# A change to a kernel

A Trainium2 kernel in Tile. Each change is traced through the code before it is run; then its result is given, and at the end why.

## The inputs

From the reference program:

~~~python
D_MODEL = 1024
BATCH = 1
SEQ = 512
DEPTH = 1
CTX_LEN = 256
GRID_W = 64
EPS = 1e-6
HG_HEADS = 4
HG_DK = 128
HG_DV = 128
HG_KDIM = HG_HEADS * HG_DK
HG_WIDTH = HG_HEADS * HG_DV
CHUNK = 32
HY_WIDTH = 512
HY_SHORT = 3
HY_EMB = 33
HY_FILTER_HIDDEN = 64
HY_FILTER_SCALE = 0.05
HY_DECAY_TARGET = 1e-2
HY_FAST_PCT = 0.3
HY_SLOW_PCT = 1.5
SPLIT_POINTS = (HG_KDIM, 2 * HG_KDIM, 3 * HG_KDIM, 3 * HG_KDIM + HG_WIDTH,
                3 * HG_KDIM + 2 * HG_WIDTH, 3 * HG_KDIM + 2 * HG_WIDTH + 3 * HY_WIDTH)
IN_WIDTH = 3 * HG_KDIM + 2 * HG_WIDTH + 3 * HY_WIDTH + 2 * D_MODEL
N_GROUPS = 4
EXPERTS_PER_GROUP = 8
TOP_K = 2
D_EXPERT = 512
kernel_name = "hybrid_hgrn2_hyena_hmoe_dit_block"
F32 = jnp.float32
~~~

## The kernel

This version passes the check below.

~~~python
import math
from contextlib import ExitStack
import concourse.bass as bass
import concourse.tile as tile
from concourse import mybir
from concourse.bass import ds
from concourse._compat import with_exitstack
F32 = mybir.dt.float32
F32R = mybir.dt.float32r
BF = mybir.dt.bfloat16
I32 = mybir.dt.int32
AF = mybir.ActivationFunctionType
OP = mybir.AluOpType
AX = mybir.AxisListType
P = 128
T = 512
NT = 4
TC = 256
D = 1024
KD = 8
H = 4
EPS = 1e-6
NE = 32
CAP = 64
NEXTRA = 15
NA = 19
NB = 23
NJ = 14
NU = 3
N8 = 9
TWO_PI_HI = 6.28125
TWO_PI_LO = 2.0 * math.pi - 6.28125
MAGIC = 12582912.0
C_ID, C_MF, C_MB, C_ONE, C_TRI, C_TOK, C_I8, C_I32, C_HALF, C_N = 0, 128, 256, 384, 512, 640, 644, 652, 684, 686
@with_exitstack
def kernel_body(ctx: ExitStack, tc: tile.TileContext, a, out, dbg=None):
    nc = tc.nc
    V, G = nc.vector, nc.gpsimd
    dbg = dbg or {}
    PSUM = bass.MemoryType.PSUM
    NOSYNC = mybir.DependencyInfo(mybir.DependencyClass.NoSync, mybir.DependencyReason.DATA)
    def dump(name, tile_ap, idx=None):
        if name in dbg:
            dst = dbg[name] if idx is None else dbg[name][idx]
            nc.sync.dma_start(dst, tile_ap)
    const = ctx.enter_context(tc.tile_pool(name="const", bufs=1))
    dram = ctx.enter_context(tc.tile_pool(name="dram", bufs=1, space=bass.MemoryType.DRAM))
    pp = ctx.enter_context(tc.tile_pool(name="pp", bufs=1, space=PSUM))
    base = ctx.enter_context(tc.tile_pool(name="base", bufs=1))
    mid = ctx.enter_context(tc.tile_pool(name="mid", bufs=1))
    front = ExitStack()
    fp = front.enter_context(tc.tile_pool(name="front", bufs=1))
    def ps_mm(shape=(P, 512)):
        return pp.tile(list(shape), F32, name="ps_mm", tag="mm", bufs=4)
    def ps_t(shape=(P, 512)):
        return pp.tile(list(shape), F32, name="ps_t", tag="t", bufs=4)
    def th(name, shape=(P, 512), dt=F32):
        return fp.tile(list(shape), dt, name=name, tag="h", bufs=NB)
    def tj(name, shape=(P, 512), dt=F32):
        return fp.tile(list(shape), dt, name=name, tag="j", bufs=NJ)
    def ta(name, shape=(P, 2, 512), dt=F32):
        return mid.tile(list(shape), dt, name=name, tag="a", bufs=NA)
    def unit(name, shape, dt=F32):
        return base.tile(list(shape), dt, name=name, tag="w8", bufs=NU)
    gate, users = [None], []
    def act(o, i, f, **kw):
        r = nc.scalar.activation(o, i, f, **kw)
        if f not in (AF.Copy, AF.Identity, AF.Square):
            users.append(r)
            if gate[0] is not None:
                tc.add_manual_dep(r.ins, gate[0].ins.name, NOSYNC, reason="activation table")
        return r
    def act_set(name):
        p = nc.scalar.preload_act_table_set(name)
        for r in users:
            tc.add_manual_dep(p.ins, r.ins.name, NOSYNC, reason="activation table")
        users.clear()
        gate[0] = p
    EXPLN, SIGM, SILU = "natural_log_exp_and_others", "sigmoid_and_others", "silu_and_others"
    def mm(o, l, r, start=True, stop=True):
        nc.tensor.matmul(o, l, r, start=start, stop=stop)
    def mm3(o, l, r, start, stop):
        mm(o, l[1], r[0], start, False)
        mm(o, l[0], r[1], False, False)
        mm(o, l[0], r[0], False, stop)
    def split(view, shape):
        hi = fp.tile(list(shape), F32R, name="wh", tag="wh", bufs=2)
        lo = fp.tile(list(shape), F32R, name="wl", tag="wl", bufs=2)
        act(hi, view, AF.Copy)
        V.tensor_sub(lo, view, hi)
        return hi, lo
    cst = const.tile([P, C_N], F32, name="cst")
    nc.sync.dma_start(cst, a["k_cst"])
    ident = cst[:, C_ID:C_ID + P]
    maskf = cst[:, C_MF:C_MF + P]
    maskb = cst[:, C_MB:C_MB + P]
    ones_m = cst[:, C_ONE:C_ONE + P]
    cT = const.tile([P, 2, KD], F32, name="cT")
    nc.scalar.dma_start(cT[:, 0, :], a["c"][0].rearrange("(p k) -> p k", k=KD))
    nc.scalar.dma_start(cT[:, 1, :], a["c_ctx"].rearrange("(p k) -> p k", k=KD))
    eps_t = const.tile([P, 1], F32, name="eps_t")
    V.memset(eps_t, EPS)
    zT = th("zT")
    nc.sync.dma_start(zT[0:33], a["k_z"])
    fw = const.tile([P, 2, 64], F32, name="fw")
    nc.scalar.dma_start(fw[0:33, 0], a["hy_filt_w1"][0])
    nc.scalar.dma_start(fw[0:64, 1], a["hy_filt_w2"][0])
    fcol = const.tile([P, 4], F32, name="fcol")
    for j, n in enumerate(("hy_filt_b1", "hy_filt_freq1", "hy_filt_b2", "hy_filt_freq2")):
        nc.scalar.dma_start(fcol[0:64, j:j + 1], a[n].rearrange("o h -> h o"))
    w3 = [th(f"w3{j}") for j in range(2)]
    for j in range(2):
        nc.scalar.dma_start(w3[j][0:64], a["hy_filt_w3"][0, :, j * 512:(j + 1) * 512])
    prow = th("prow", (P, P))
    V.memset(prow, 0.0)
    nc.scalar.dma_start(prow[0:36], a["hy_conv_w"][0].rearrange("w (n p) -> (w n) p", p=P))
    nc.scalar.dma_start(prow[36:48], a["hy_conv_b"][0].rearrange("(n p) -> n p", p=P))
    nc.scalar.dma_start(prow[48:52], a["hy_d"][0].rearrange("(n p) -> n p", p=P))
    nc.scalar.dma_start(prow[52:68], a["hgrn_lb"].rearrange("l d (h p) -> (l d h) p", p=P))
    nc.scalar.dma_start(prow[68:69], a["hgrn_norm_g"])
    n1c = const.tile([P, KD], F32, name="n1c")
    nc.scalar.dma_start(n1c, a["norm1_g"][0].rearrange("(p k) -> p k", k=KD))
    bcol = const.tile([P, 2, KD], F32, name="bcol")
    nc.scalar.dma_start(bcol, a["ada_b"][0, 0:2 * D].rearrange("(m p k) -> p m k", m=2, k=KD))
    prm = const.tile([P, P], F32, name="prm")
    pt = ps_t((P, P))
    nc.tensor.transpose(pt, prow, ident)
    V.tensor_copy(prm, pt)
    def cw(w, n):
        return prm[:, w * 12 + n:w * 12 + n + 1]
    def cb(n):
        return prm[:, 36 + n:37 + n]
    def hyd(n):
        return prm[:, 48 + n:49 + n]
    ng = prm[:, 68:69]
    xs_d = dram.tile([T, D], F32, name="xs_d")
    mrow_d = dram.tile([4, D], F32, name="mrow_d")
    tabf = [th(f"tabf{m}", (P, 2, 256)) for m in range(4)]
    for m in range(4):
        nc.sync.dma_start(tabf[m], a["k_tabf"][:, m])
    dec = [th(f"dec{m}") for m in range(4)]
    for m in range(4):
        nc.sync.dma_start(dec[m], a["k_dec"][m])
    xts = []
    for i in range(NT):
        x = ta("x", (P, D))
        nc.sync.dma_start(x, a["x"][0, i * P:(i + 1) * P, :])
        xts.append(x)
    cpos = th("cpos")
    nc.sync.dma_start(cpos, a["k_cpos"])
    rpos = [th("rpos") for i in range(NT)]
    for i in range(NT):
        nc.sync.dma_start(rpos[i], a["k_rpos"][i])
    ada_v = a["ada_w"][0].rearrange("(p k) n -> p k n", k=KD)
    w_in_v = a["w_in"][0].rearrange("(p k) n -> p k n", k=KD)
    def ada_rows(c0, ks, p):
        for k in ks:
            aw = unit("aw", (P, 2048))
            nc.sync.dma_start(aw, ada_v[:, k, c0:c0 + 2048])
            for j in range(4):
                mm(p[32 * j:32 * j + 32], ccs[:, k, :], aw[:, j * 512:(j + 1) * 512], k == 0, k == KD - 1)
    def columns2(c0, c1):
        w = unit("wi", (P, 2, KD, P))
        nc.sync.dma_start(w[:, 0], w_in_v[:, :, c0:c0 + P])
        nc.sync.dma_start(w[:, 1], w_in_v[:, :, c1:c1 + P])
        return w[:, 0], w[:, 1]
    def columns(c0):
        w = unit("wi", (P, KD, 256))
        nc.sync.dma_start(w, w_in_v[:, :, c0:c0 + 256])
        return w[:, :, 0:P], w[:, :, P:2 * P]
    ccs = const.tile([P, KD, 32], F32, name="ccs")
    V.memset(ccs, 0.0)
    act_set(SILU)
    for j in range(2):
        act(ccs[:, :, j], cT[:, j, :], AF.Silu)
    def sin_layer(ps, b, f, nm):
        x = th(nm + "a")[0:64]
        V.tensor_scalar(x, ps, fcol[0:64, b:b + 1], fcol[0:64, f:f + 1], op0=OP.add, op1=OP.mult)
        n = th(nm + "n")[0:64]
        V.tensor_scalar(n, x, 1.0 / (2.0 * math.pi), MAGIC, op0=OP.mult, op1=OP.add)
        V.tensor_scalar(n, n, MAGIC, None, op0=OP.subtract)
        V.scalar_tensor_tensor(x, n, -TWO_PI_HI, x, op0=OP.mult, op1=OP.add)
        V.scalar_tensor_tensor(x, n, -TWO_PI_LO, x, op0=OP.mult, op1=OP.add)
        V.tensor_scalar(x, x, 3.1415925, -3.1415925, op0=OP.min, op1=OP.max)
        s = th(nm + "s")[0:64]
        act(s, x, AF.Sin)
        return s
    pz = ps_t()
    mm(pz[0:64], fw[0:33, 0], zT[0:33])
    h1 = sin_layer(pz[0:64], 0, 1, "f1")
    pz = ps_t()
    mm(pz[0:64], fw[0:64, 1], h1)
    h2f = sin_layer(pz[0:64], 2, 3, "f2")
    act_set(EXPLN)
    def rstd_of(x, nm, junk, n=D):
        ss = const.tile([P, 1], F32, name=nm + "s", tag="st", bufs=8)
        act(junk, x, AF.Square, accum_out=ss)
        act(ss, ss, AF.Ln, scale=1.0 / n, bias=eps_t)
        r = const.tile([P, 1], F32, name=nm + "r", tag="st", bufs=8)
        act(r, ss, AF.Exp, scale=-0.5)
        return r
    for i, x in enumerate(xts):
        V.tensor_add(x[:, 0:512], x[:, 0:512], rpos[i])
        G.tensor_add(x[:, 512:1024], x[:, 512:1024], cpos)
        nc.scalar.dma_start(xs_d[i * P:(i + 1) * P, :], x)
        r = rstd_of(x, "x", th("junk", (P, D), BF))
        act(x, x, AF.Copy, scale=r)
    pada = ps_t()
    ada_rows(0, range(KD), pada)
    mr = th("mr")
    V.tensor_copy(mr, pada)
    pc = ps_t((P, KD, 2, 2))
    idv = ident.rearrange("p (x b) -> p x b", b=64)
    for k in range(KD):
        for hh in range(2):
            mm(pc[64 * hh:64 * hh + 64, k], mr[:, k::8], idv[:, :, 32 * hh:32 * hh + 2])
    mc = const.tile([P, KD, 2, 2], F32, name="mc")
    V.tensor_copy(mc, pc)
    gc = const.tile([P, 2, KD], F32, name="gc")
    sc = const.tile([P, 2, KD], F32, name="sc")
    for j in range(2):
        V.tensor_add(sc[:, j, :], mc[:, :, 0, j], bcol[:, 0, :])
        V.tensor_add(gc[:, j, :], mc[:, :, 1, j], bcol[:, 1, :])
        V.scalar_tensor_tensor(gc[:, j, :], gc[:, j, :], 1.0, n1c, op0=OP.add, op1=OP.mult)
    def norm_T(tiles, j, dst):
        n = len(tiles)
        for k in range(KD):
            p = (ps_mm if k % 2 and n == NT else ps_t)((P, n * P))
            for i, x in enumerate(tiles):
                nc.tensor.transpose(p[:, i * P:(i + 1) * P], x[:, k::8], ident)
            h = th("hraw", (P, n * P))
            V.tensor_scalar(h, p, gc[:, j, k:k + 1], sc[:, j, k:k + 1], op0=OP.mult, op1=OP.add)
            hi, lo = dst(k)
            act(hi, h, AF.Copy)
            (G if k % 2 else V).tensor_sub(lo, h, hi)
    hT = [ta("hT", dt=F32R) for k in range(KD)]
    norm_T(xts, 0, lambda k: (hT[k][:, 0], hT[k][:, 1]))
    hp, hm = [], []
    for m in range(4):
        f = th(f"hf{m}")
        b = th(f"hb{m}")
        for j, dst in ((0, f), (1, b)):
            ph = ps_t()
            mm(ph, h2f[:, m * P:(m + 1) * P], w3[j][0:64])
            V.tensor_mul(dst, ph, dec[m])
        if m == 0:
            V.memset(b[0:1], 0.0)
        s = th(f"hp{m}")
        G.tensor_add(s, f, b)
        G.tensor_sub(b, f, b)
        hp.append(s)
        hm.append(b)
    def dft(b, srcs_c, srcs_s, new):
        r = []
        for cs, src in ((0, srcs_c), (2, srcs_s)):
            p2 = []
            for par in range(2):
                p = ps_t()
                for aa in range(2):
                    mm(p, tabf[cs + par][:, aa, b * P:(b + 1) * P], src[par * 2 + aa], aa == 0, aa == 1)
                p2.append(p)
            o = th("dto")
            act(o, p2[1], AF.Copy)
            x, y = new()
            V.tensor_add(x, p2[0], o)
            if cs == 0:
                V.tensor_sub(y, p2[0], o)
            else:
                V.tensor_sub(y, o, p2[0])
            r += [x, y]
        return r
    def new_a():
        t = ta("spec")
        return t[:, 0], t[:, 1]
    kf = [dft(b, hp, hm, new_a) for b in range(2)]
    def proj(w, with_ctx=False):
        hi, lo = split(w, (P, KD, P))
        p = ps_mm()
        for k in range(KD):
            mm3(p, (hi[:, k], lo[:, k]), (hT[k][:, 0], hT[k][:, 1]), k == 0, k == KD - 1)
        if not with_ctx:
            return p
        q = ps_mm((P, TC))
        for k in range(KD):
            mm3(q, (hi[:, k], lo[:, k]), (hcT[k // 2][:, k % 2, 0], hcT[k // 2][:, k % 2, 1]), k == 0, k == KD - 1)
        return p, q
    def conv3(u, p, n):
        act(u, p, AF.Identity, scale=cw(1, n), bias=cb(n))
        V.scalar_tensor_tensor(u[:, 1:T], p[:, 0:T - 1], cw(0, n), u[:, 1:T], op0=OP.mult, op1=OP.add)
        V.scalar_tensor_tensor(u[:, 0:T - 1], p[:, 1:T], cw(2, n), u[:, 0:T - 1], op0=OP.mult, op1=OP.add)
    def norm_ctx():
        cts = []
        for i in range(2):
            x = ta("xc", (P, D))
            nc.scalar.dma_start(x, a["ctx"][0, i * P:(i + 1) * P, :])
            r = rstd_of(x, "x", th("junk", (P, D), BF))
            act(x, x, AF.Copy, scale=r)
            cts.append(x)
        hcT = [ta("hcT", (P, 2, 2, TC), F32R) for k in range(KD // 2)]
        norm_T(cts, 1, lambda k: (hcT[k // 2][:, k % 2, 0], hcT[k // 2][:, k % 2, 1]))
        return hcT
    ut2 = [ta("u") for j in range(2)]
    u = [ut2[j // 2][:, j % 2] for j in range(4)]
    for j in range(4):
        wv, w1 = columns2(2560 + P * j, 3072 + P * j)
        conv3(u[j], proj(wv), j)
        x1 = tj("x1")
        conv3(x1, proj(w1), 4 + j)
        G.tensor_mul(u[j], u[j], x1)
        if j == 0:
            hcT = norm_ctx()
        c0 = 2048 + 2048 * (j // 2)
        if j % 2 == 0:
            brow = tj("brow")
            G.memset(brow, 0.0)
            nc.scalar.dma_start(brow[0:128:32], a["ada_b"][0, c0:c0 + 2048].rearrange("(j n) -> j n", n=512))
            pada = ps_t()
        ada_rows(c0, range(4 * (j % 2), 4 * (j % 2) + 4), pada)
        if j % 2 == 1:
            mr = tj("mr")
            V.tensor_add(mr, pada, brow)
            nc.scalar.dma_start(mrow_d.rearrange("m (j n) -> (m j) n", n=512)[2 * j - 2:2 * j + 2], mr[0:128:32])
    ut = []
    for m in range(4):
        par, aa = divmod(m, 2)
        p = ps_t()
        for j in range(4):
            nc.tensor.transpose(p[:, j * P:(j + 1) * P], u[j][:, 256 * aa + par:256 * aa + 256:2], ident)
        x = th(f"ut{m}")
        act(x, p, AF.Copy)
        ut.append(x)
    Y = []
    for b in range(2):
        re0, re1, s0, s1 = dft(b, ut, ut, lambda: (th("dx"), th("dy")))
        kr0, kr1, ks0, ks1 = kf[b]
        pr = []
        for re, s, kr, ks in ((re0, s0, kr0, ks0), (re1, s1, kr1, ks1)):
            t = th("yt")
            V.tensor_mul(t, s, ks)
            yr = th("yr")
            V.tensor_mul(yr, re, kr)
            V.tensor_sub(yr, yr, t)
            G.tensor_mul(s, s, kr)
            V.tensor_mul(re, re, ks)
            V.tensor_add(re, re, s)
            pr.append((yr, re))
        (yr0, ys0), (yr1, ys1) = pr
        A, B, C, Dd = (th(f"Y{n}{b}") for n in range(4))
        V.tensor_add(A, yr0, yr1)
        V.tensor_sub(B, yr0, yr1)
        G.tensor_sub(C, ys0, ys1)
        G.tensor_add(Dd, ys0, ys1)
        Y.append((A, B, C, Dd))
    tabi = [th(f"tabi{m}", (P, 2, 256)) for m in range(4)]
    for m in range(4):
        nc.scalar.dma_start(tabi[m], a["k_tabi"][:, m])
    x02 = [ta("x0") for j in range(2)]
    x0 = [x02[j // 2][:, j % 2] for j in range(4)]
    for j in range(0, 4, 2):
        for n, w in enumerate(columns(3584 + P * j)):
            conv3(x0[j + n], proj(w), 8 + j + n)
    yb = []
    for j in range(4):
        p = ps_t((P, 2, 256))
        js = slice(j * P, (j + 1) * P)
        for par in range(2):
            n = 0
            for b in range(2):
                for y, tb in ((Y[b][par], par), (Y[b][2 + par], 2 + par)):
                    mm(p[:, par], y[:, js], tabi[tb][:, b, :], n == 0, n == 3)
                    n += 1
        t = th("ybt")
        V.scalar_tensor_tensor(t.rearrange("c (q r) -> c r q", r=2), u[j].rearrange("c (q r) -> c r q", r=2),
                               hyd(j), p, op0=OP.mult, op1=OP.add)
        V.tensor_mul(t, t, x0[j])
        dump("y_b", t, j)
        hl = ta("yb", dt=F32R)
        act(hl[:, 0], t, AF.Copy)
        G.tensor_sub(hl[:, 1], t, hl[:, 0])
        yb.append((hl[:, 0], hl[:, 1]))
    lbc = const.tile([P, 3, 8], F32, name="lbc")
    mx = const.tile([P, 8], F32, name="lbm")
    V.tensor_max(mx, prm[:, 52:60], prm[:, 60:68])
    e01 = const.tile([P, 2, 8], F32, name="lbe")
    V.tensor_sub(e01[:, 0], prm[:, 52:60], mx)
    V.tensor_sub(e01[:, 1], prm[:, 60:68], mx)
    act(e01, e01, AF.Exp)
    V.tensor_add(lbc[:, 2], e01[:, 0], e01[:, 1])
    V.reciprocal(lbc[:, 2], lbc[:, 2])
    V.tensor_mul(lbc[:, 0], e01[:, 0], lbc[:, 2])
    V.tensor_scalar(lbc[:, 1], lbc[:, 0], -1.0, 1.0, op0=OP.mult, op1=OP.add)
    def lb(d, h):
        return lbc[:, 0, d * 4 + h:d * 4 + h + 1]
    def oml(d, h):
        return lbc[:, 1, d * 4 + h:d * 4 + h + 1]
    smask = fp.tile([P, T + 32], F32, name="smask")
    V.memset(smask, 1.0)
    V.memset(smask[:, 0:T:32], 0.0)
    one_c = smask[:, 1:2]
    Z, ZC, VB, VC, Q, S = {}, {}, {}, {}, {}, {}
    def proj_head(h):
        ws = columns2(512 + P * h, 1024 + P * h)
        ZC[h] = tj("zc", (P, 2, TC))
        for d in range(2):
            p, q = proj(ws[d], True)
            Z[d, h] = tj("z")
            act(Z[d, h], p, AF.Copy)
            V.tensor_copy(ZC[h][:, d], q)
        wv, wq = columns2(1536 + P * h, P * h)
        p, q = proj(wv, True)
        vT = tj("vT")
        act(vT, p, AF.Copy)
        vcT = tj("vcT", (P, TC))
        V.tensor_copy(vcT, q)
        VB[h] = tj("vb", (P, 4, P))
        p = ps_mm((P, 4, P))
        for b in range(4):
            nc.tensor.transpose(p[:, b], vT[:, b * P:(b + 1) * P], ident)
        act(VB[h], p, AF.Copy)
        VC[h] = tj("vc", (P, 2, P))
        p = ps_mm((P, 2, P))
        for b in range(2):
            nc.tensor.transpose(p[:, b], vcT[:, b * P:(b + 1) * P], ident)
        V.tensor_copy(VC[h], p)
        p = proj(wq)
        Q[h] = tj("q")
        act(Q[h], p, AF.Copy)
    def sig_head(h):
        act_set(SIGM)
        sgc = th("sgc", (P, 2, TC))
        act(sgc, ZC[h], AF.Sigmoid)
        act(ZC[h], ZC[h], AF.Sigmoid, scale=-1.0)
        sg = []
        for d in range(2):
            sg.append(th("sg"))
            act(sg[d], Z[d, h], AF.Sigmoid)
            act(Z[d, h], Z[d, h], AF.Sigmoid, scale=-1.0)
        act_set(EXPLN)
        for d in range(2):
            act(sgc[:, d], sgc[:, d], AF.Ln, scale=oml(d, h), bias=lb(d, h))
            act(sg[d], sg[d], AF.Ln, scale=oml(d, h), bias=lb(d, h))
        return sgc, sg
    AT = [fp.tile([P, 4, P], F32, name=f"AT{i}") for i in range(2)]
    for x in AT:
        G.memset(x, 0.0)
    S2 = {}
    def ctx_state(d, h, lf):
        if d == 0:
            S2[h] = ta("S", (P, 2, 4, P))
        r = th("cr", (P, TC))
        if d == 0:
            V.memset(r[:, TC - 1:TC], 0.0)
            V.tensor_tensor_scan(r[:, 0:TC - 1][:, ::-1], one_c.to_broadcast([P, TC - 1]), lf[:, 1:TC][:, ::-1], 0.0,
                                 op0=OP.mult, op1=OP.add)
        else:
            V.memset(r[:, 0:1], 0.0)
            V.tensor_tensor_scan(r[:, 1:TC], one_c.to_broadcast([P, TC - 1]), lf[:, 0:TC - 1], 0.0,
                                 op0=OP.mult, op1=OP.add)
        act(r, r, AF.Exp)
        V.scalar_tensor_tensor(r, ZC[h][:, d], oml(d, h), r, op0=OP.mult, op1=OP.mult)
        p = ps_t((P, TC))
        for b in range(2):
            nc.tensor.transpose(p[:, b * P:(b + 1) * P], r[:, b * P:(b + 1) * P], ident)
        kt = th("ckt", (P, TC))
        act(kt, p, AF.Copy)
        s = S2[h][:, d]
        S[d, h] = s
        p = ps_t((P, P))
        for b in range(2):
            mm(p, kt[:, b * P:(b + 1) * P], VC[h][:, b], b == 0, b == 1)
        V.tensor_copy(s[:, 0 if d == 0 else 3, :], p)
    def r4(x):
        return x.rearrange("p (b l c) -> p b l c", l=4, c=32)
    def r16(x):
        return x.rearrange("p (j c) -> p j c", c=32)
    def gla(d, h, lf):
        kk, q = Z[d, h], Q[h]
        c = th("c")
        if d == 0:
            V.tensor_tensor_scan(c, smask[:, 0:T], lf, 0.0, op0=OP.mult, op1=OP.add)
            mid, end = 16, 31
        else:
            V.tensor_tensor_scan(c[:, ::-1], smask[:, 1:T + 1][:, ::-1], lf[:, ::-1], 0.0, op0=OP.mult, op1=OP.add)
            mid, end = 15, 0
        c16 = r16(c)
        Qp = th("Qp")
        V.tensor_sub(r16(Qp), c16, c16[:, :, mid:mid + 1].to_broadcast([P, 16, 32]))
        Ke = th("Ke")
        V.tensor_sub(r16(Ke), c16[:, :, end:end + 1].to_broadcast([P, 16, 32]), c16)
        E = const.tile([P, 4, 4], F32, name="E", tag="E", bufs=2)
        act(E, c[:, end::32].rearrange("p (b l) -> p b l", l=4), AF.Exp)
        Kp = th("Kp")
        act(Kp, Qp, AF.Exp, scale=-1.0)
        act(Qp, Qp, AF.Exp)
        act(Ke, Ke, AF.Exp)
        Qe = c
        act(Qe, c, AF.Exp)
        V.tensor_mul(Qp, Qp, q)
        V.scalar_tensor_tensor(Kp, kk, oml(d, h), Kp, op0=OP.mult, op1=OP.mult)
        V.tensor_mul(Qe, Qe, q)
        V.scalar_tensor_tensor(Ke, kk, oml(d, h), Ke, op0=OP.mult, op1=OP.mult)
        F = const.tile([P, 4, 16], F32, name="F", tag="F", bufs=2)
        G.memset(F, 1.0)
        G.tensor_copy(F[:, :, 1], E[:, :, 0])
        G.tensor_mul(F[:, :, 2], E[:, :, 0], E[:, :, 1])
        G.tensor_mul(F[:, :, 3], F[:, :, 2], E[:, :, 2])
        G.tensor_copy(F[:, :, 6], E[:, :, 3])
        G.tensor_mul(F[:, :, 5], E[:, :, 2], E[:, :, 3])
        G.tensor_mul(F[:, :, 4], F[:, :, 5], E[:, :, 1])
        G.tensor_mul(F[:, :, 8], F[:, :, 2], F[:, :, 5])
        e1, e2 = E[:, :, 1], E[:, :, 2]
        if d == 0:
            G.tensor_copy(F[:, :, 10], e1)
            G.tensor_mul(F[:, :, 11], e1, e2)
            G.tensor_copy(F[:, :, 13], e2)
            up, dn = F[:, :, 0:4], F[:, :, 4:8]
        else:
            G.tensor_mul(F[:, :, 9], e1, e2)
            G.tensor_copy(F[:, :, 10], e2)
            G.tensor_copy(F[:, :, 12], e1)
            up, dn = F[:, :, 4:8], F[:, :, 0:4]
        fa, fb = F[:, :, 9:12], F[:, :, 12:14]
        KU = th("KU")
        G.tensor_mul(r4(KU), r4(Ke), dn[:, :, :, None].to_broadcast([P, 4, 4, 32]))
        Za = th("Za")[:, 0:384].rearrange("p (b l c) -> p b l c", l=3, c=32)
        sa = slice(1, 4) if d == 0 else slice(0, 3)
        G.tensor_mul(Za, r4(Qe)[:, :, sa], fa[:, :, :, None].to_broadcast([P, 4, 3, 32]))
        Zb = th("Zb")[:, 0:256].rearrange("p (b l c) -> p b l c", l=2, c=32)
        sb = slice(2, 4) if d == 0 else slice(0, 2)
        G.tensor_mul(Zb, r4(Qe)[:, :, sb], fb[:, :, :, None].to_broadcast([P, 4, 2, 32]))
        Zi = th("Zi")
        G.tensor_mul(r4(Zi), r4(Qe), up[:, :, :, None].to_broadcast([P, 4, 4, 32]))
        bs = (0, 1, 2) if d == 0 else (3, 2, 1)
        pk = ps_t((P, 3, P))
        for n, b in enumerate(bs):
            nc.tensor.transpose(pk[:, n], KU[:, b * P:(b + 1) * P], ident)
        kut = th("kut")[:, 0:384].rearrange("p (b c) -> p b c", c=P)
        act(kut, pk, AF.Copy)
        pu = ps_t((P, 3, P))
        for n, b in enumerate(bs):
            mm(pu[:, n], kut[:, n], VB[h][:, b])
        s = S[d, h]
        for n, b in enumerate(bs):
            nb = b + 1 if d == 0 else b - 1
            V.scalar_tensor_tensor(s[:, nb], s[:, b], F[:, b, 8:9], pu[:, n], op0=OP.mult, op1=OP.add)
        ps = ps_t((P, 4, P))
        for b in range(4):
            for i in range(4):
                k = slice(b * P + 32 * i, b * P + 32 * i + 32)
                o = ps[32 * i:32 * i + 32, b]
                mm(o[:, 32 * i:32 * i + 32], Kp[:, k], Qp[:, k])
                if d == 0:
                    if i == 0:
                        mm(o[:, 32:128], Ke[:, k], Za[:, b])
                    elif i == 1:
                        mm(o[:, 64:128], Ke[:, k], Zb[:, b])
                    elif i == 2:
                        mm(o[:, 96:128], Ke[:, k], Qe[:, b * P + 96:b * P + 128])
                else:
                    if i == 3:
                        mm(o[:, 0:96], Ke[:, k], Za[:, b])
                    elif i == 2:
                        mm(o[:, 0:64], Ke[:, k], Zb[:, b])
                    elif i == 1:
                        mm(o[:, 0:32], Ke[:, k], Qe[:, b * P:b * P + 32])
        at = AT[d]
        for i in range(4):
            pr = slice(32 * i, 32 * i + 32)
            ts = slice(32 * i, P) if d == 0 else slice(0, 32 * i + 32)
            n = ts.stop - ts.start
            m = (maskf if d == 0 else maskb)[pr, ts]
            V.tensor_mul(at[pr, :, ts], ps[pr, :, ts], m[:, None, :].to_broadcast([32, 4, n]))
        return at, Zi
    def core(h, sgc, sg):
        for d in range(2):
            ctx_state(d, h, sgc[:, d])
        atf, zf = gla(0, h, sg[0])
        atb, zb = gla(1, h, sg[1])
        po = ps_t()
        for b in range(4):
            o = po[:, b * P:(b + 1) * P]
            v = VB[h][:, b]
            mm(o, v, atf[:, b], True, False)
            mm(o, v, atb[:, b], False, False)
            mm(o, S[0, h][:, b], zf[:, b * P:(b + 1) * P], False, False)
            mm(o, S[1, h][:, b], zb[:, b * P:(b + 1) * P], False, True)
        ot = th("ot")
        V.tensor_scalar(ot, po, ng, None, op0=OP.mult)
        sq = th("sq")
        act(sq, po, AF.Square)
        pm = ps_t()
        mm(pm, ones_m, sq)
        V.tensor_copy(sq, pm)
        return ot, sq
    def readout(ot, sq):
        act(sq, sq, AF.Ln, bias=eps_t)
        act(sq, sq, AF.Exp, scale=-0.5)
        V.tensor_mul(ot, ot, sq)
        return ot
    O = {}
    late = None
    proj_head(0)
    for h in range(4):
        r = sig_head(h)
        if late is not None:
            O[h - 1] = readout(*late)
        late = core(h, *r)
        if h < 3:
            proj_head(h + 1)
    wp_v = [a[n][0].rearrange("(k p) n -> p k n", p=P) for n in ("w_proj_a", "w_proj_b")]
    def branch_cols(j, c0):
        w = unit("wp", (P, 4, 512))
        nc.sync.dma_start(w, wp_v[j][:, :, c0:c0 + 512])
        return [w[:, :, i * P:(i + 1) * P] for i in range(4)]
    def branch(w, y):
        hi, lo = split(w, (P, 4, P))
        p = ps_mm()
        for k in range(4):
            mm3(p, (hi[:, k], lo[:, k]), y[k], k == 0, k == 3)
        return p
    gr = []
    for c in range(2):
        for w in columns(2048 + 256 * c):
            x = tj("g")
            act(x, proj(w), AF.Copy)
            gr.append(x)
    gb, pb = [], []
    for n in range(8):
        if n % 4 == 0:
            wb = branch_cols(1, n * P)
        x = tj("pb")
        V.tensor_copy(x, branch(wb[n % 4], yb))
        pb.append(x)
        if n % 2 == 0:
            wg = columns(5120 + n * P)
        x = tj("gb")
        act(x, proj(wg[n % 2]), AF.Copy)
        gb.append(x)
    O[3] = readout(*late)
    act_set(SIGM)
    ya = []
    for h in range(4):
        s = th("sgg")
        act(s, gr[h], AF.Sigmoid)
        G.tensor_mul(s, s, gr[h])
        V.tensor_mul(s, s, O[h])
        dump("y_a", s, h)
        hl = ta("ya", dt=F32R)
        act(hl[:, 0], s, AF.Copy)
        G.tensor_sub(hl[:, 1], s, hl[:, 0])
        ya.append((hl[:, 0], hl[:, 1]))
    mix = []
    for n in range(8):
        if n % 2 == 0:
            wg = columns(4096 + n * P)
        if n % 4 == 0:
            wa = branch_cols(0, n * P)
        act(gb[n], gb[n], AF.Sigmoid)
        G.tensor_mul(gb[n], gb[n], pb[n])
        e = tj("ga")
        act(e, proj(wg[n % 2]), AF.Sigmoid)
        V.tensor_mul(e, e, branch(wa[n % 4], ya))
        G.tensor_add(e, e, gb[n])
        dump("mixed", e, n)
        hl = ta("mix", dt=F32R)
        act(hl[:, 0], e, AF.Copy)
        V.tensor_sub(hl[:, 1], e, hl[:, 0])
        mix.append((hl[:, 0], hl[:, 1]))
    act_set(EXPLN)
    front.close()
    post = ctx.enter_context(tc.tile_pool(name="post", bufs=1, reuse_waits="tile"))
    def pt_(name, shape, tag=None, bufs=1, dt=F32):
        return post.tile(list(shape), dt, name=name, tag=tag or name, bufs=bufs)
    def unit2(name, shape, dt=F32):
        return post.tile(list(shape), dt, name=name, tag="v8", bufs=N8)
    rows_v = [mrow_d[m:m + 1, :].to_broadcast([P, D]) for m in range(4)]
    bcu = [unit2("bcu", (P, 2, D)) for j in range(2)]
    gt1, n2b, s2b, g2b = bcu[0][:, 0], bcu[0][:, 1], bcu[1][:, 0], bcu[1][:, 1]
    nc.scalar.dma_start(gt1, rows_v[0])
    nc.scalar.dma_start(s2b, rows_v[1])
    nc.scalar.dma_start(g2b, rows_v[2])
    nc.scalar.dma_start(n2b, a["norm2_g"].to_broadcast([P, D]))
    V.scalar_tensor_tensor(g2b, g2b, 1.0, n2b, op0=OP.add, op1=OP.mult)
    wr = pt_("wr", (P, KD, 36))
    nc.scalar.dma_start(wr[:, :, 0:4], a["moe_router_g_w"][0].rearrange("(p k) g -> p k g", k=KD))
    for g in range(4):
        nc.scalar.dma_start(wr[:, :, 4 + 8 * g:12 + 8 * g], a["moe_router_e_w"][0, g].rearrange("(p k) e -> p k e", k=KD))
    rb = pt_("rb", (P, 36))
    nc.scalar.dma_start(rb[:, 0:4], a["moe_router_g_b"].to_broadcast([P, 4]))
    nc.scalar.dma_start(rb[:, 4:36], a["moe_router_e_b"].rearrange("o g e -> o (g e)").to_broadcast([P, 32]))
    w_out_v = a["w_out"][0].rearrange("(k p) d -> p k d", p=P)
    def out_half(hf):
        r = []
        for kk in range(2):
            w = unit("wo", (P, 4, 512))
            nc.sync.dma_start(w, w_out_v[:, 4 * kk:4 * kk + 4, hf * 512:(hf + 1) * 512])
            for k in range(4):
                if hf == 0:
                    hl = ta("wo", dt=F32R)
                elif k % 2 == 0:
                    hl2 = unit2("wo", (P, 2, 2, 512), F32R)
                    hl = hl2[:, 0]
                else:
                    hl = hl2[:, 1]
                act(hl[:, 0], w[:, k], AF.Copy)
                V.tensor_sub(hl[:, 1], w[:, k], hl[:, 0])
                r.append((hl[:, 0], hl[:, 1]))
        return r
    xacc = []
    for i in range(NT):
        x = ta("xacc", (P, D))
        nc.scalar.dma_start(x, xs_d[i * P:(i + 1) * P, :])
        xacc.append(x)
    def out_proj(i, hf, wo):
        p = ps_mm()
        for k in range(KD):
            mm3(p, tuple(m[:, i * P:(i + 1) * P] for m in mix[k]), wo[k], k == 0, k == KD - 1)
        hs = slice(hf * 512, (hf + 1) * 512)
        t = pt_("wt", (P, 512), "hid", 2)
        V.tensor_mul(t, p, gt1[:, hs])
        G.tensor_add(xacc[i][:, hs], xacc[i][:, hs], t)
    wo = out_half(0)
    for i in range(NT):
        out_proj(i, 0, wo)
    wo = out_half(1)
    L = pt_("L", (P, NT, 36))
    hh2 = []
    for i in range(NT):
        out_proj(i, 1, wo)
        x = xacc[i]
        h = ta("h2", (P, D))
        hh2.append(h)
        dump("x_new", x, i)
        r = rstd_of(x, "x", h)
        V.scalar_tensor_tensor(h, x, r, g2b, op0=OP.mult, op1=OP.mult)
        V.tensor_add(h, h, s2b)
        dump("h2", h, i)
        hT2 = ta("hT2", (P, KD, P))
        for k in range(0, KD, 4):
            p = ps_t((P, 4, P))
            for j in range(4):
                nc.tensor.transpose(p[:, j], h[:, k + j::8], ident)
            act(hT2[:, k:k + 4], p, AF.Copy)
        p = ps_t((P, 36))
        for k in range(KD):
            mm(p, hT2[:, k], wr[:, k], k == 0, k == KD - 1)
        V.tensor_add(L[:, i], p, rb)
    dump("L", L)
    gt2 = ta("gt2", (P, D))
    nc.scalar.dma_start(gt2, rows_v[3])
    i8 = cst[:, C_I8:C_I8 + 8]
    i32 = cst[:, C_I32:C_I32 + 32]
    def rt(name, shape, dt=F32):
        return pt_(name, [P] + list(shape), dt=dt)
    tri_b = rt("tri_b", (P,), BF)
    V.tensor_copy(tri_b, cst[:, C_TRI:C_TRI + P])
    one_b = rt("one_b", (P,), BF)
    V.memset(one_b, 1.0)
    iota = rt("iota", (T,))
    G.iota(iota, pattern=[[1, T]], base=1, channel_multiplier=0, allow_small_or_imprecise_dtypes=True)
    def first_max(x, n, nm):
        m = rt(nm + "m", (NT,))
        V.tensor_reduce(m, x, axis=AX.X, op=OP.max)
        v = rt(nm + "v", (NT, n))
        V.tensor_tensor(v, x, m[:, :, None].to_broadcast([P, NT, n]), op=OP.is_ge)
        V.scalar_tensor_tensor(v, v, -8.0, i8[:, None, 0:n].to_broadcast([P, NT, n]), op0=OP.mult, op1=OP.add)
        mi = rt(nm + "i", (NT,))
        V.tensor_reduce(mi, v, axis=AX.X, op=OP.min)
        oh = rt(nm + "o", (NT, n))
        V.tensor_tensor(oh, v, mi[:, :, None].to_broadcast([P, NT, n]), op=OP.is_equal)
        return oh, m
    ohg, gm = first_max(L[:, :, 0:4], 4, "rg")
    le = L[:, :, 4:36].rearrange("p t (g e) -> p t g e", g=4)
    prod = rt("prod", (NT, 4, 8))
    V.tensor_tensor(prod, le, ohg[:, :, :, None].to_broadcast([P, NT, 4, 8]), op=OP.mult)
    el = rt("el", (NT, 8))
    V.tensor_reduce(el, prod.rearrange("p t g e -> p t e g"), axis=AX.X, op=OP.add)
    oh1, m1 = first_max(el, 8, "r1")
    el2 = rt("el2", (NT, 8))
    V.scalar_tensor_tensor(el2, oh1, -1e30, el, op0=OP.mult, op1=OP.add)
    oh2, m2 = first_max(el2, 8, "r2")
    A2 = rt("A2", (NT, 4, 8), BF)
    A1 = rt("A1", (NT, 4, 8), BF)
    A = rt("A", (NT, NE), BF)
    ohgb = ohg[:, :, :, None].to_broadcast([P, NT, 4, 8])
    V.tensor_tensor(A1, ohgb, oh1[:, :, None, :].to_broadcast([P, NT, 4, 8]), op=OP.mult)
    V.tensor_tensor(A2, ohgb, oh2[:, :, None, :].to_broadcast([P, NT, 4, 8]), op=OP.mult)
    A1f, A2f = (x.rearrange("p t g e -> p t (g e)") for x in (A1, A2))
    V.tensor_add(A, A1f, A2f)
    pre = rt("pre", (NT + 1, NE), BF)
    V.memset(pre[:, 0], 0.0)
    for i in range(NT):
        V.tensor_add(pre[:, i + 1], pre[:, i], A[:, i])
    pq = ps_t((P, NT + 1, NE))
    mm(pq[:, 0:NT], tri_b, A, True, False)
    mm(pq[:, 0:NT], one_b, pre[:, 0:NT], False, True)
    mm(pq[:, NT], one_b, pre[:, NT], True, True)
    place = rt("place", (NT, NE))
    V.scalar_tensor_tensor(place, pq[:, 0:NT], 1.0, A, op0=OP.add, op1=OP.mult)
    cnt = rt("cnt", (NE,))
    V.tensor_copy(cnt, pq[:, NT])
    eg = rt("eg", (NT, 4))
    V.tensor_tensor(eg, L[:, :, 0:4], gm[:, :, None].to_broadcast([P, NT, 4]), op=OP.subtract)
    act(eg, eg, AF.Exp)
    ptop = rt("ptop", (NT,))
    V.tensor_reduce(ptop, eg, axis=AX.X, op=OP.add)
    V.reciprocal(ptop, ptop)
    W = rt("W", (2, NT))
    V.tensor_sub(W[:, 1], m2, m1)
    act(W[:, 1], W[:, 1], AF.Exp)
    V.tensor_scalar(W[:, 0], W[:, 1], 1.0, None, op0=OP.add)
    V.reciprocal(W[:, 0], W[:, 0])
    V.tensor_mul(W[:, 0], W[:, 0], ptop)
    V.tensor_mul(W[:, 1], W[:, 0], W[:, 1])
    aux = rt("aux", (NT, NE, 2))
    V.tensor_copy(aux[:, :, :, 0], cst[:, C_TOK:C_TOK + 4][:, :, None].to_broadcast([P, NT, NE]))
    t1 = rt("wt1", (NT, NE))
    V.tensor_tensor(t1, A1f, W[:, 0][:, :, None].to_broadcast([P, NT, NE]), op=OP.mult)
    t2 = rt("wt2", (NT, NE))
    V.tensor_tensor(t2, A2f, W[:, 1][:, :, None].to_broadcast([P, NT, NE]), op=OP.mult)
    V.tensor_add(aux[:, :, :, 1], t1, t2)
    xo = rt("xo", (3, NE))
    V.tensor_scalar(xo[:, 0], cnt, float(CAP), None, op0=OP.is_gt)
    for m in range(2, T // CAP):
        V.scalar_tensor_tensor(xo[:, 0], cnt, float(m * CAP), xo[:, 0], op0=OP.is_gt, op1=OP.add)
    V.tensor_tensor_scan(xo[:, 2], one_b[:, 0:NE], xo[:, 0], 0.0, op0=OP.mult, op1=OP.add)
    V.tensor_sub(xo[:, 1], xo[:, 2], xo[:, 0])
    act_set(SILU)
    wsrc = [a["moe_w_gate"][0].rearrange("g j (p k) f -> (g j) p k f", k=8),
            a["moe_w_up"][0].rearrange("g j (p k) f -> (g j) p k f", k=8),
            a["moe_w_down"][0].rearrange("g j (p k) d -> (g j) p k d", k=4)]
    wd_k = a["moe_w_down"][0].rearrange("g j (k p) d -> (g j) p k d", p=P)
    ring = [0]
    def load(u, e):
        r = []
        for half in range(2):
            k = 4 if u < 2 else 2
            new = unit if ring[0] % (NU + N8) < NU else unit2
            ring[0] += 1
            w = new("ew", (P, k, 2048 // k))
            ks = slice(k * half, k * half + k)
            if isinstance(e, int):
                nc.sync.dma_start(w, wsrc[u][e][:, ks])
            else:
                src = wd_k if u == 2 else wsrc[u]
                nc.sync.dma_start(w, src[ds(e, 1)].rearrange("o p k f -> (o p) k f")[:, ks])
            r.append(w)
        return r
    def one_hot(pl, n):
        oh = pt_("oh", (P, NT, 2, CAP), "oh", 2)
        V.tensor_tensor(oh[:, :, 0:n], iota[:, None, None, 0:CAP].to_broadcast([P, NT, n, CAP]),
                        pl[:, :, :, None].to_broadcast([P, NT, n, CAP]), op=OP.is_equal)
        return oh
    def slot_info(oh, sel, auxs):
        p = ps_t((P, 2))
        for hh in range(2):
            for i in range(NT):
                mm(p[64 * hh:64 * hh + 64], oh[:, i, sel[hh]], auxs[hh][:, i, :], i == 0, i == NT - 1)
        si = pt_("si", (P, 4), "si", 2)
        V.tensor_copy(si[:, 0:2], p)
        return si
    def spread(si, half=None):
        o = pt_("ohw", (P, T), "ohw", 2, F32R)
        if half is None:
            V.tensor_scalar(o, iota, si[:, 0:1], None, op0=OP.is_equal)
        else:
            V.tensor_scalar(o, iota, si[:, 0:1], half, op0=OP.is_equal, op1=OP.mult)
        return o
    def gather(oh, n):
        xg = ta("xg", (P, KD, P))
        for k in range(0, KD, 4):
            p = ps_t((P, 4, P))
            for j in range(4):
                for i in range(NT):
                    mm(p[:, j, 0:n * CAP], hh2[i][:, k + j::8], oh[:, i, 0:n].rearrange("p a b -> p (a b)"),
                       i == 0, i == NT - 1)
            if k == 0:
                act(xg[:, k:k + 4, 0:n * CAP], p[:, :, 0:n * CAP], AF.Copy)
            else:
                V.tensor_copy(xg[:, k:k + 4, 0:n * CAP], p[:, :, 0:n * CAP])
        return xg
    def pair(j):
        es = (2 * j, 2 * j + 1)
        oh = one_hot(place[:, :, 2 * j:2 * j + 2], 2)
        xg = gather(oh, 2)
        si = slot_info(oh, (0, 1), [aux[:, :, e] for e in es])
        ow = spread(si)
        gu = []
        for u in range(2):
            w = [load(u, e) for e in es]
            p = ps_mm()
            for k in range(KD):
                for hh in range(2):
                    mm(p[64 * hh:64 * hh + 64], xg[:, k, 64 * hh:64 * hh + 64], w[hh][k // 4][:, k % 4],
                       k == 0, k == KD - 1)
            gu.append(p)
        hd = pt_("hd", (P, 512), "hid", 2)
        act(hd, gu[0], AF.Silu)
        V.tensor_mul(hd, hd, gu[1])
        p = ps_t((P, 4, P))
        for k in range(4):
            nc.tensor.transpose(p[:, k], hd[:, k::4], ident)
        hT = pt_("hT", (P, 4, P), "hT", 2)
        act(hT, p, AF.Copy)
        w = [load(2, e) for e in es]
        py = [ps_mm() for hf in range(2)]
        for k in range(4):
            for hf in range(2):
                for hh in range(2):
                    mm(py[hf][64 * hh:64 * hh + 64], hT[:, k, 64 * hh:64 * hh + 64],
                       w[hh][k // 2][:, k % 2, hf * 512:(hf + 1) * 512], k == 0, k == 3)
        yf, yh, yl = ta("y"), ta("yh", dt=F32R), ta("yl", dt=F32R)
        for hf in range(2):
            V.scalar_tensor_tensor(yf[:, hf], py[hf], si[:, 1:2], gt2[:, hf * 512:(hf + 1) * 512],
                                   op0=OP.mult, op1=OP.mult)
            act(yh[:, hf], yf[:, hf], AF.Copy)
            G.tensor_sub(yl[:, hf], yf[:, hf], yh[:, hf])
        for i in range(NT):
            for hf in range(2):
                p = ps_t()
                mm(p, ow[:, i * P:(i + 1) * P], yl[:, hf], True, False)
                mm(p, ow[:, i * P:(i + 1) * P], yh[:, hf], False, True)
                xs = xacc[i][:, hf * 512:(hf + 1) * 512]
                V.tensor_add(xs, xs, p)
    def extra(n):
        q = pt_("q", (P, 3, NE), "xq", 1)
        V.tensor_scalar(q[:, 0], xo[:, 1], n, None, op0=OP.is_le)
        V.scalar_tensor_tensor(q[:, 0], xo[:, 2], n, q[:, 0], op0=OP.is_gt, op1=OP.mult)
        s = pt_("s", (P, 4), "xs", 1)
        V.scalar_tensor_tensor(q[:, 1], q[:, 0], 1.0, i32, op0=OP.mult, op1=OP.mult, accum_out=s[:, 0:1])
        V.tensor_scalar(q[:, 1], xo[:, 1], n, -1.0, op0=OP.subtract, op1=OP.add)
        V.scalar_tensor_tensor(q[:, 2], q[:, 1], float(CAP), q[:, 0], op0=OP.mult, op1=OP.mult, accum_out=s[:, 1:2])
        ei = pt_("ei", (P, 1), "ei", 1, I32)
        V.tensor_copy(ei, s[:, 0:1])
        e = nc.values_load(ei[0:1, 0:1], engines=[mybir.EngineType.SP], min_val=0, max_val=NE - 1)
        t = pt_("t", (P, NT, NE), "xt", 1)
        au = pt_("au", (P, NT, 2), "xau", 1)
        pl = pt_("pl", (P, NT, 1), "xpl", 1)
        qb = q[:, 0][:, None, :].to_broadcast([P, NT, NE])
        V.tensor_copy(au[:, :, 0], aux[:, :, 0, 0])
        V.tensor_tensor(t, aux[:, :, :, 1], qb, op=OP.mult)
        V.tensor_reduce(au[:, :, 1], t, axis=AX.X, op=OP.add)
        V.tensor_tensor(t, place, qb, op=OP.mult)
        V.tensor_reduce(pl[:, :, 0], t, axis=AX.X, op=OP.add)
        V.tensor_scalar(pl, pl, s[:, 1:2], None, op0=OP.add)
        oh = one_hot(pl, 1)
        xg = gather(oh, 1)
        si = slot_info(oh, (0, 0), [au, au])
        ow = [spread(si, cst[:, C_HALF + hf:C_HALF + hf + 1]) for hf in range(2)]
        gu = []
        for u in range(2):
            w = load(u, e)
            p = ps_mm((P, 256))
            for k in range(KD):
                for hh in range(2):
                    mm(p[64 * hh:64 * hh + 64], xg[:, k, 0:CAP], w[k // 4][:, k % 4, 256 * hh:256 * hh + 256],
                       k == 0, k == KD - 1)
            gu.append(p)
        hd = pt_("hd", (P, 256), "hid", 2)
        act(hd, gu[0], AF.Silu)
        V.tensor_mul(hd, hd, gu[1])
        p = ps_t((P, 2, 2, CAP))
        for k in range(2):
            nc.tensor.transpose(p[:, k], hd[:, k * P:(k + 1) * P], ident)
        hT = pt_("hT", (P, 2, 2, CAP), "hT", 2)
        act(hT, p, AF.Copy)
        w = load(2, e)
        py = ps_mm()
        for k in range(4):
            for hf in range(2):
                mm(py[64 * hf:64 * hf + 64], hT[:, k % 2, k // 2], w[k // 2][:, k % 2, hf * 512:(hf + 1) * 512],
                   k == 0, k == 3)
        yf, yh, yl = ta("y"), ta("yh", dt=F32R), ta("yl", dt=F32R)
        y = yf[:, 0]
        for hf in range(2):
            r = slice(64 * hf, 64 * hf + 64)
            V.scalar_tensor_tensor(y[r], py[r], si[r, 1:2], gt2[r, hf * 512:(hf + 1) * 512], op0=OP.mult, op1=OP.mult)
        act(yh[:, 0], y, AF.Copy)
        G.tensor_sub(yl[:, 0], y, yh[:, 0])
        for i in range(NT):
            for hf in range(2):
                p = ps_t()
                mm(p, ow[hf][:, i * P:(i + 1) * P], yl[:, 0], True, False)
                mm(p, ow[hf][:, i * P:(i + 1) * P], yh[:, 0], False, True)
                xs = xacc[i][:, hf * 512:(hf + 1) * 512]
                V.tensor_add(xs, xs, p)
    nx = rt("nx", (1,))
    V.memset(nx, 0.0)
    for j in range(NE // 2):
        pair(j)
        if j == 7:
            extra(nx)
    nxi = rt("nxi", (1,), I32)
    V.tensor_copy(nxi, xo[:, 2, NE - 1:NE])
    rv = nc.values_load(nxi[0:1, 0:1], min_val=0, max_val=NEXTRA)
    with tc.If(rv > 1):
        with tc.For_i(1, NEXTRA + 1, 1):
            V.tensor_scalar(nx, nx, 1.0, None, op0=OP.add)
            extra(nx)
    fg = ta("fg", (P, D))
    nc.scalar.dma_start(fg, a["final_norm_g"][None, :].to_broadcast([P, D]))
    act_set(EXPLN)
    for i in range(NT):
        o = hh2[i]
        r = rstd_of(xacc[i], "f", o)
        V.scalar_tensor_tensor(o, xacc[i], r, fg, op0=OP.mult, op1=OP.mult)
        nc.sync.dma_start(out[0, i * P:(i + 1) * P], o)
_INS = ['x', 'c', 'ctx', 'c_ctx', 'ada_w', 'ada_b', 'norm1_g', 'norm2_g', 'w_in', 'hgrn_lb', 'hgrn_norm_g',
        'hy_conv_w', 'hy_conv_b', 'hy_filt_w1', 'hy_filt_b1', 'hy_filt_freq1', 'hy_filt_w2', 'hy_filt_b2',
        'hy_filt_freq2', 'hy_filt_w3', 'hy_d', 'w_proj_a', 'w_proj_b', 'w_out', 'moe_router_g_w',
        'moe_router_g_b', 'moe_router_e_w', 'moe_router_e_b', 'moe_w_gate', 'moe_w_up', 'moe_w_down',
        'final_norm_g']
def constants():
    import numpy as np
    f = np.float32
    p = np.arange(P)
    cst = np.zeros((P, C_N), f)
    cst[:, C_ID:C_ID + P] = np.eye(P)
    cst[:, C_MF:C_MF + P] = p[:, None] <= p[None, :]
    cst[:, C_MB:C_MB + P] = p[:, None] >= p[None, :]
    cst[:, C_ONE:C_ONE + P] = 1.0 / P
    cst[:, C_TRI:C_TRI + P] = p[:, None] < p[None, :]
    cst[:, C_TOK:C_TOK + 4] = np.arange(4)[None, :] * P + p[:, None] + 1
    cst[:, C_I32:C_I32 + 32] = np.arange(32)[None, :]
    cst[:, C_HALF] = p < 64
    cst[:, C_HALF + 1] = p >= 64
    cst[:, C_I8:C_I8 + 8] = np.arange(8)[None, :]
    q = D // 4
    om = (f(1.0) / np.power(f(10000.0), np.arange(q, dtype=f) / f(q), dtype=f)).astype(f)
    def emb(n):
        g = (np.arange(n, dtype=f)[:, None] * om[None, :]).astype(np.float64)
        return np.concatenate([np.sin(g), np.cos(g)], axis=1).astype(f)
    t = np.arange(T)
    rpos = emb(T // 64)[t // 64].reshape(NT, P, 512)
    cpos = emb(64)[p % 64]
    order = np.concatenate([2 * np.arange(256), 2 * np.arange(256) + 1])
    tl = np.linspace(0.0, 1.0, T, dtype=f)
    bands = 16
    ang = ((f(2.0 * math.pi) * np.arange(T, dtype=f) / f(T))[:, None]
           * np.linspace(1e-4, bands - 1, bands, dtype=f)[None, :]).astype(np.float64)
    z = np.concatenate([tl[:, None], np.cos(ang), -np.sin(ang)], axis=1).astype(f)
    z = np.ascontiguousarray(z[order].T)
    dl = np.abs(np.linspace(math.log(1e-2) / 1.5, math.log(1e-2) / 0.3, 512, dtype=f))
    dec = np.exp((-tl[:, None] * dl[None, :]).astype(np.float64)).astype(f)[order].reshape(4, P, 512)
    fr = (2 * np.arange(256) + 1)[:, None]
    te = 2 * np.arange(256)[None, :]
    th = [((fr * (te + s)) % 2048) * (np.pi / 1024.0) for s in (0, 1)]
    mats = [np.cos(th[0]), np.cos(th[1]), np.sin(th[0]), np.sin(th[1])]
    tabf = np.stack([m.T.reshape(2, P, 256).transpose(1, 0, 2) for m in mats], axis=1).astype(f)
    tabi = np.stack([(m / 512.0).reshape(2, P, 256).transpose(1, 0, 2) for m in mats], axis=1).astype(f)
    return {k: np.ascontiguousarray(v) for k, v in
            dict(k_cst=cst, k_rpos=rpos, k_cpos=cpos, k_z=z, k_dec=dec, k_tabf=tabf, k_tabi=tabi).items()}
def build(nc, inputs, dbg_shapes=None):
    import numpy as _np
    arrays, aps = {}, {}
    for name in _INS:
        arrays[f"in_{name}_dram"] = _np.ascontiguousarray(inputs[name])
    for name, v in constants().items():
        arrays[f"in_{name}_dram"] = v
    for key, v in arrays.items():
        aps[key[3:-5]] = nc.dram_tensor(key, v.shape, mybir.dt.from_np(v.dtype), kind="ExternalInput").ap()
    out = nc.dram_tensor("out_0_dram", (1, T, D), F32, kind="ExternalOutput").ap()
    dbg = {k: nc.dram_tensor(f"dbg_{k}", s, F32, kind="ExternalOutput").ap() for k, s in (dbg_shapes or {}).items()}
    with tile.TileContext(nc) as tc:
        kernel_body(tc, aps, out, dbg)
    return arrays
def kernel(**inputs):
    import concourse.bacc as _bacc
    from concourse.bass_utils import run_bass_kernel_spmd as _run
    nc = _bacc.Bacc("TRN2", target_bir_lowering=False, num_devices=1)
    arrays = build(nc, inputs)
    r = _run(nc, [arrays], core_ids=[0])
    return r.results[0]["out_0_dram"]
~~~

## The check

Each version is built for the chip and then run in the instruction-level simulator with its race detector on. The run must end, and the outputs must be finite and agree with the reference within bounds. A version can fail by a data race, a semaphore race, a deadlock, NaN or inf, wrong values, a read of memory that it has not written, or a refusal by the build. The simulator fills memory that was never written with NaN and refuses most reads of bytes that still belong to an earlier tile. Tile gives a tile its slot at its first write; tiles of one tag take their slots in the order in which the code first writes them, while other ready work may be reordered; a deadlock over slots is found when the kernel is built.

## Change 1, to the kernel above

~~~diff
--- before.py
+++ after.py
@@ -831,20 +831,23 @@
             a["moe_w_down"][0].rearrange("g j (p k) d -> (g j) p k d", k=4)]
     wd_k = a["moe_w_down"][0].rearrange("g j (k p) d -> (g j) p k d", p=P)
     ring = [0]
-    def load(u, e):
-        r = []
+    def fetch(u, e, half):
+        k = 4 if u < 2 else 2
+        new = unit if ring[0] % (NU + N8) < NU else unit2
+        ring[0] += 1
+        w = new("ew", (P, k, 2048 // k))
+        ks = slice(k * half, k * half + k)
+        if isinstance(e, int):
+            nc.sync.dma_start(w, wsrc[u][e][:, ks])
+        else:
+            src = wd_k if u == 2 else wsrc[u]
+            nc.sync.dma_start(w, src[ds(e, 1)].rearrange("o p k f -> (o p) k f")[:, ks])
+        return w
+    def load2(u, es):
+        r = [[], []]
         for half in range(2):
-            k = 4 if u < 2 else 2
-            new = unit if ring[0] % (NU + N8) < NU else unit2
-            ring[0] += 1
-            w = new("ew", (P, k, 2048 // k))
-            ks = slice(k * half, k * half + k)
-            if isinstance(e, int):
-                nc.sync.dma_start(w, wsrc[u][e][:, ks])
-            else:
-                src = wd_k if u == 2 else wsrc[u]
-                nc.sync.dma_start(w, src[ds(e, 1)].rearrange("o p k f -> (o p) k f")[:, ks])
-            r.append(w)
+            for hh in range(2):
+                r[hh].append(fetch(u, es[hh], half))
         return r
     def one_hot(pl, n):
         oh = pt_("oh", (P, NT, 2, CAP), "oh", 2)
@@ -856,7 +859,7 @@
         for hh in range(2):
             for i in range(NT):
                 mm(p[64 * hh:64 * hh + 64], oh[:, i, sel[hh]], auxs[hh][:, i, :], i == 0, i == NT - 1)
-        si = pt_("si", (P, 4), "si", 2)
+        si = pt_("si", (P, 4), "si", 4)
         V.tensor_copy(si[:, 0:2], p)
         return si
     def spread(si, half=None):
@@ -879,15 +882,14 @@
             else:
                 V.tensor_copy(xg[:, k:k + 4, 0:n * CAP], p[:, :, 0:n * CAP])
         return xg
-    def pair(j):
-        es = (2 * j, 2 * j + 1)
+    def prepare(j):
         oh = one_hot(place[:, :, 2 * j:2 * j + 2], 2)
         xg = gather(oh, 2)
-        si = slot_info(oh, (0, 1), [aux[:, :, e] for e in es])
-        ow = spread(si)
+        return xg, slot_info(oh, (0, 1), [aux[:, :, 2 * j], aux[:, :, 2 * j + 1]])
+    def hidden(j, xg):
         gu = []
         for u in range(2):
-            w = [load(u, e) for e in es]
+            w = load2(u, (2 * j, 2 * j + 1))
             p = ps_mm()
             for k in range(KD):
                 for hh in range(2):
@@ -897,12 +899,16 @@
         hd = pt_("hd", (P, 512), "hid", 2)
         act(hd, gu[0], AF.Silu)
         V.tensor_mul(hd, hd, gu[1])
+        return hd
+    def turn(hd):
         p = ps_t((P, 4, P))
         for k in range(4):
             nc.tensor.transpose(p[:, k], hd[:, k::4], ident)
         hT = pt_("hT", (P, 4, P), "hT", 2)
         act(hT, p, AF.Copy)
-        w = [load(2, e) for e in es]
+        return hT
+    def down(j, hT, si):
+        w = load2(2, (2 * j, 2 * j + 1))
         py = [ps_mm() for hf in range(2)]
         for k in range(4):
             for hf in range(2):
@@ -915,6 +921,8 @@
                                    op0=OP.mult, op1=OP.mult)
             act(yh[:, hf], yf[:, hf], AF.Copy)
             G.tensor_sub(yl[:, hf], yf[:, hf], yh[:, hf])
+        return spread(si), yh, yl
+    def add_back(ow, yh, yl):
         for i in range(NT):
             for hf in range(2):
                 p = ps_t()
@@ -949,7 +957,7 @@
         ow = [spread(si, cst[:, C_HALF + hf:C_HALF + hf + 1]) for hf in range(2)]
         gu = []
         for u in range(2):
-            w = load(u, e)
+            w = [fetch(u, e, half) for half in range(2)]
             p = ps_mm((P, 256))
             for k in range(KD):
                 for hh in range(2):
@@ -964,7 +972,7 @@
             nc.tensor.transpose(p[:, k], hd[:, k * P:(k + 1) * P], ident)
         hT = pt_("hT", (P, 2, 2, CAP), "hT", 2)
         act(hT, p, AF.Copy)
-        w = load(2, e)
+        w = [fetch(2, e, half) for half in range(2)]
         py = ps_mm()
         for k in range(4):
             for hf in range(2):
@@ -986,10 +994,21 @@
                 V.tensor_add(xs, xs, p)
     nx = rt("nx", (1,))
     V.memset(nx, 0.0)
+    xg, si = prepare(0)
+    hd = hidden(0, xg)
+    y = None
     for j in range(NE // 2):
-        pair(j)
+        if j < NE // 2 - 1:
+            xg, si2 = prepare(j + 1)
+        hT = turn(hd)
+        if y is not None:
+            add_back(*y)
+        y = down(j, hT, si)
+        if j < NE // 2 - 1:
+            hd, si = hidden(j + 1, xg), si2
         if j == 7:
             extra(nx)
+    add_back(*y)
     nxi = rt("nxi", (1,), I32)
     V.tensor_copy(nxi, xo[:, 2, NE - 1:NE])
     rv = nc.values_load(nxi[0:1, 0:1], min_val=0, max_val=NEXTRA)
~~~

### Trace

1. The hunks in diff order.
 - `load` becomes `fetch(u, e, half)`, one ring tile per call (tags `w8`, 3 slots, and `v8`, 9 slots). `load2` calls it in half-major order.
 - Tag `si` goes from 2 to 4 slots.
 - `pair` is cut into `prepare` (tags `oh`, `a`, `si`, PSUM `t`), `hidden` (ring, PSUM `mm`, `hid`), `turn` (PSUM `t`, `hT`), `down` (ring, `mm`, three `a` tiles, then `spread(si)` on tag `ohw`) and `add_back` (PSUM `t`, `xacc`).
 - `extra` uses `fetch` twice per operand instead of `load`.
 - The main loop is software-pipelined: `add_back` of pair j-1 runs in trip j, and `extra(nx)` still sits at the end of trip 7. A last `add_back(*y)` follows the loop.

2. Indices of `load2`. `r[hh].append(fetch(u, es[hh], half))` over half 0, 1 and hh 0, 1 makes r[0] = [half 0, half 1] of the even expert and r[1] the same of the odd one. `hidden` reads `w[hh][k // 4][:, k % 4]` with k 0..7, and `down` reads `w[hh][k // 2][:, k % 2, ...]` with k 0..3. Both index [hh][half] correctly. In `extra`, `w[k // 4]` and `w[k // 2]` get a list of two. No call of `load` remains. Closed.

3. The weight ring. The counter cycles 12 fetches over 3 `unit` and 9 `unit2` tiles. A pair makes 4 + 4 + 4 = 12 fetches. In trip j the order is `down(j)` (4), then `hidden(j+1)` (8), each consumed by the matmuls written right after it. No weight tile is held across a later stage. The half-major order also matches the k-order of use. Closed.

4. Tag `si`. `prepare(j+1)` writes si2 while si of j is still unread by `down(j)`, so 2 are live. At trip 7, `si` is pair 8's and `extra` adds one more; 4 slots cover it. Growth is two [P,4] fp32 tiles, which is small. The rebinding `hd, si = hidden(j + 1, xg), si2` evaluates the right side first, and `down(j, hT, si)` was called before it, so pair j uses its own si. Closed.

5. Tags `hid`, `hT`, `oh`. hd(j+1) is first written after `turn(hd)` of j, so one is carried over. At trip 7, hd(8) is live and `extra` writes its own hd: two slots, two tiles, and extra's hd is read by extra's own transposes. hT and oh are each consumed within their own stage sequence. Closed.

6. Tag `a`, 19 slots. xacc takes 4, hh2 4 and gt2 1, leaving 10. Live at the peak in the loop are xg, yh and yl of the previous pair, then yf, yh and yl of the next. At trip 7 the carried yh(7) and yl(7) stay, and extra adds xg, yf, yh and yl: 6 of 10, and pair 8's xg has been read by `hidden(8)`. Closed.

7. Tag `ohw`, 2 slots: `o = pt_("ohw", (P, T), "ohw", 2, F32R)`. In an ordinary trip j, `add_back(*y)` reads ow(j-1) before `down(j)` writes ow(j) in `return spread(si), yh, yl`. So only one is carried, and ow(j) can take the other slot.

8. Trip 7 by hand. `add_back` consumes ow(6), and `y = down(7, ...)` writes ow(7). `hidden(8)` follows. Then `extra(nx)` runs `ow = [spread(si, cst[...]) for hf in range(2)]`, which first-writes two more `ohw` tiles, call them xA and xB. The allocation order of the tag is ..., ow(6), ow(7), xA, xB. Is a slot there for xB? xA takes the slot of ow(6). xB needs the slot of ow(7) to be released. The readers of ow(7) are the matmuls `mm(p, ow[:, i * P:(i + 1) * P], yl[:, hf], True, False)` and its yh partner inside `add_back(*y)`. That call comes in trip 8, after all of `extra` in code order.

9. Could the scheduler run trip 8's `add_back` matmuls before xB? Their ow(7), yh(7) and yl(7) inputs are ready, so a reorder is worth testing. Each of them first-writes a `p = ps_t()`, tag `t`, and tiles of one tag are first written in code order. Ahead of them in tag `t` come extra's tiles: two from `gather`, one from `slot_info`, one for the transposes, and eight from extra's closing loop. In that closing loop, hf = 1 does `mm(p, ow[hf][:, i * P:(i + 1) * P], yl[:, 0], True, False)`, whose operand `ow[1]` is xB. That p cannot be first written until xB exists. Trip 8's add_back tiles come after it in tag `t`.

10. The cycle is: xB waits for the release of ow(7); that release waits for the trip-8 `add_back` matmuls; those wait for a tag-`t` slot after extra's hf = 1 tile; that tile waits for xB. Every edge is fixed by a printed line. Four PSUM slots give no escape, because it is the order of first writes that blocks, not their number. A second tie: trip 8's `V.tensor_add(xs, xs, p)` comes after extra's add on the same `xacc`, so it cannot go ahead either. In the unchanged code ow(7) was fully read inside `pair(7)` before `extra`, so the two slots sufficed.

11. Remaining places. `extra` inside `For_i` comes after the final `add_back(*y)`, so no ow is carried into it. PSUM `mm`: py(j) takes 2 and gu(j+1) takes 2, written in code order, with py read by `down` before gu. `y = None` guards the first trip, and the last trip skips `prepare` and `hidden`. Pair results are added once each: pairs 0..14 in trips 1..15, and pair 15 after the loop. Values would be right if it were schedulable.

12. Forecast. The `ohw` shortage at trip 7 holds on every schedule and involves slots, so it is met while the kernel is built, before any simulation. No other fault was found. The version is expected to fail with a deadlock over the `ohw` slots.

Verdict before the run: it deadlocks (chance of passing: 3 in 100).

### Result

The version deadlocked.

~~~text
DeadlockException: Deadlock detected!
Tile ohw_6235 (needed by I-6236, InstTensorScalarPtr from kernel.py::870) is waiting for a slot of tag 'ohw' (without tag= or offset=, a tile's tag is its name) of pool 'post' (bufs=2); all of that tag's slots are held by ohw_6100, ohw_6233.
Tile oh_6697 (needed by I-6698, InstTensorTensor from kernel.py::854) is waiting for a slot of tag 'oh' (without tag= or offset=, a tile's tag is its name) of pool 'post' (bufs=2); all of that tag's slots are held by oh_6339, oh_6518.
Tile ew_6607 (needed by I-6608, InstDMACopy from kernel.py::841) is waiting for a slot of tag 'w8' of pool 'base' (bufs=3); all of that tag's slots are held by ew_6428, ew_6494, ew_6496.
Tile ew_6609 (needed by I-6610, InstDMACopy from kernel.py::841) is waiting for a slot of tag 'v8' of pool 'post' (bufs=9); all of that tag's slots are held by ew_6430, ew_6432, ew_6434, ew_6465, ew_6467, ew_6469, ew_6471, ew_6490, ew_6492.
If the tiles on a line above must be live at the same time, raise bufs= for their tag or give some of them another tag.
  line 1090, in kernel: arrays = build(nc, inputs)
  line 1083, in build: with tile.TileContext(nc) as tc:
~~~

## Trying a fix

Steps 8 to 10 found it. `ohw_6235`, asked for at line 870, is xB; `ohw_6100` is ow(7) and `ohw_6233` is xA, filling bufs=2. The `oh`, `w8` and `v8` lines are later waiters. The repair must stop carrying `ow` across `extra`; carrying the smaller `si` suffices.

~~~diff
--- before.py
+++ after.py
@@ -922,6 +922,7 @@
             act(yh[:, hf], yf[:, hf], AF.Copy)
             G.tensor_sub(yl[:, hf], yf[:, hf], yh[:, hf])
-        return spread(si), yh, yl
-    def add_back(ow, yh, yl):
+        return si, yh, yl
+    def add_back(si, yh, yl):
+        ow = spread(si)
         for i in range(NT):
             for hf in range(2):
~~~

Each `ow` is now written and read inside `add_back`, so `extra` finds both `ohw` slots free of carried tiles. The cost is a longer life for `si`: around trip 8 the tiles of pairs 7, 8 and 9 and that of `extra` make four, exactly the tag's slots. Tag `a` still peaks within its ten spare slots, and no space is added. What remains is a fault that the build's deadlock hid from the simulator. Chance of passing: 90 in 100.

The patched version passed the check.

The pass confirms that two `ohw` slots suffice and that no other fault shows; the patched version was not run on a chip. The patch cures the fault and keeps the pipelining, with `extra(nx)` still ahead of pair 7's add-back. It gives up writing `ow` already in `down`, and `si` lives a stage longer. A third `ohw` slot would be another place to mend, with its space untried, so the words before the run that the repair "must stop carrying `ow`" were too strong.

## Why change 1 failed

The deciding rule is stated with the check: tiles of one tag are first written in code order. So a tile that waits for a slot also holds back whatever its readers would let through in another tag, here PSUM tag `t`. Before the change, `pair(7)` ended with the matmuls that read its `ow`, and `extra` came after them in code order, so no `ohw` tile was carried into it.

On a chip. The build stops while the instructions are being ordered, so no program exists and nothing reaches a chip.

The trace in hindsight. Steps 8 to 10 decided it, and they hold. The recount of extra's `t` tiles stands: two, one, one and eight. Trip 8's `prepare(9)` and `turn` write `t` tiles ahead of `add_back` too, which only lengthens the queue. The slot of xA is no way out either: its readers for i = 1 to 3 write `t` tiles that come after the first hf = 1 tile.

Step 6's peak holds in code order only: "6 of 10" counts no tile whose readers run late. At trip 7, xg(8) is freed only once the matmuls of `hidden(8)` have run, and yf(7) only once its readers have, so more than 6 may be held. The patched version passed with the same 19 slots.

Step 11's claim about the values is supported by the patched version's pass.

To carry over. When a loop is software-pipelined so that a tile's readers move to the next trip, count that tag's slots in every trip, those that also run an occasional extra block included. Check too whether the delayed readers first-write tiles of some tag, here PSUM `t`, that queue behind tiles written earlier in code order, such as that block's.
